# A change to a kernel

A Trainium2 kernel in raw Bass. Each change is traced through the code before it is run; then its result is given, and at the end why.

## The inputs

From the reference program:

~~~python
D_MODEL = 1024
BATCH = 1
SEQ = 256
DEPTH = 2
N_HEADS = 16
HEAD_DIM = D_MODEL // N_HEADS
Q_CHUNK = 64
NEG_INF = -1e30
LN_EPS = 1e-5
MOBA_BLOCK = 256
MOBA_TOPK = 3
NSA_KV_HEADS = 4
NSA_GROUP = N_HEADS // NSA_KV_HEADS
CMP_LEN = 32
CMP_STRIDE = 16
CMP_HIDDEN = 256
SLC_BLOCK = 64
SLC_TOPN = 16
SLC_LOCAL = 2
WINDOW = 512
REL_BUCKETS = 32
REL_MAX_DIST = 128
N_EXPERTS = 32
N_GROUPS = 8
EXPERTS_PER_GROUP = N_EXPERTS // N_GROUPS
TOP_K = 2
D_EXPERT = 512
MOE_BLOCK = 128
N_MOBA_LAYERS = (DEPTH + 1) // 2
N_NSA_LAYERS = DEPTH // 2
DEEPNORM_ALPHA = (2 * DEPTH) ** 0.25
DEEPNORM_BETA = (8 * DEPTH) ** -0.25
kernel_name = 'moba_nsa_deepnorm_grouped_moe'
_drawn_inputs = setup_inputs
def setup_inputs(seed: int = 0) -> dict:
    key = jax.random.key(seed)
    ks = jax.random.split(key, 20)
    nrm = lambda k, shape, s: jax.random.normal(k, shape, jnp.float32) * s
    HD = N_HEADS * HEAD_DIM
    d_in_nsa = HD + 6 * NSA_KV_HEADS * HEAD_DIM + 3 * N_HEADS
    return dict(
        x=nrm(ks[0], (BATCH, SEQ, D_MODEL), 1.0),
        rel_bias=nrm(ks[1], (REL_BUCKETS, N_HEADS), 0.5),
        router_w=nrm(ks[2], (D_MODEL, N_EXPERTS), D_MODEL ** -0.5),
        router_b=nrm(ks[3], (N_EXPERTS,), 0.01),
        ln_g=1.0 + nrm(ks[4], (DEPTH, 2, D_MODEL), 0.05),
        ln_b=nrm(ks[5], (DEPTH, 2, D_MODEL), 0.05),
        moba_w_in=nrm(ks[6], (N_MOBA_LAYERS, D_MODEL, 3 * HD), D_MODEL ** -0.5),
        moba_w_out=nrm(ks[7], (N_MOBA_LAYERS, HD, D_MODEL), DEEPNORM_BETA * HD ** -0.5),
        nsa_w_in=nrm(ks[8], (N_NSA_LAYERS, D_MODEL, d_in_nsa), D_MODEL ** -0.5),
        nsa_w_out=nrm(ks[9], (N_NSA_LAYERS, HD, D_MODEL), DEEPNORM_BETA * HD ** -0.5),
        nsa_pos_k=nrm(ks[10], (N_NSA_LAYERS, CMP_LEN, HEAD_DIM), 0.1),
        nsa_pos_v=nrm(ks[11], (N_NSA_LAYERS, CMP_LEN, HEAD_DIM), 0.1),
        nsa_ck_w1=nrm(ks[12], (N_NSA_LAYERS, CMP_LEN * HEAD_DIM, CMP_HIDDEN), (CMP_LEN * HEAD_DIM) ** -0.5),
        nsa_ck_w2=nrm(ks[13], (N_NSA_LAYERS, CMP_HIDDEN, HEAD_DIM), CMP_HIDDEN ** -0.5),
        nsa_cv_w1=nrm(ks[14], (N_NSA_LAYERS, CMP_LEN * HEAD_DIM, CMP_HIDDEN), (CMP_LEN * HEAD_DIM) ** -0.5),
        nsa_cv_w2=nrm(ks[15], (N_NSA_LAYERS, CMP_HIDDEN, HEAD_DIM), CMP_HIDDEN ** -0.5),
        moe_w_gate=nrm(ks[16], (DEPTH, N_EXPERTS, D_MODEL, D_EXPERT), D_MODEL ** -0.5),
        moe_w_up=nrm(ks[17], (DEPTH, N_EXPERTS, D_MODEL, D_EXPERT), D_MODEL ** -0.5),
        moe_w_down=nrm(ks[18], (DEPTH, N_EXPERTS, D_EXPERT, D_MODEL), DEEPNORM_BETA * D_EXPERT ** -0.5),
    )
def setup_inputs(seed=0):
    import zlib
    import numpy as np
    out = dict(_drawn_inputs(seed))
    spreads = {}
    factors = {'nsa_pos_k': 25.074, 'nsa_pos_v': 2.732}
    for name, (base, spread) in spreads.items():
        noise = np.random.default_rng([zlib.crc32(name.encode()), seed]).standard_normal(out[name].shape)
        drawn = base * np.exp(spread * noise) if base else spread * noise
        out[name] = __import__('jax').numpy.asarray(drawn.astype(out[name].dtype))
    for name, factor in factors.items():
        out[name] = (out[name] * factor).astype(out[name].dtype)
    return out
~~~

## The kernel

This version passes the check below. Parts that the changes do not touch are left out, as marked.

~~~python
from contextlib import ExitStack
import numpy as np
import concourse.bass as bass
from concourse import mybir
F32 = mybir.dt.float32
I32 = mybir.dt.int32
U32 = mybir.dt.uint32
ALU = mybir.AluOpType
ACT = mybir.ActivationFunctionType
AX = mybir.AxisListType.X
P = 128
D = 1024
SEQ = 256
NT = SEQ // P
KT = D // P
# ... lines 16 to 23 left out
E, EG, NG = 32, 4, 8
# ... lines 25 to 40 left out
def t5_buckets(n):
    exact = BUCKETS // 2
    nf = np.maximum(n, 1).astype(np.float32)
    large = exact + (np.log(nf / np.float32(exact)) / np.float32(np.log(MAX_DIST / exact))
                     * (BUCKETS - exact)).astype(np.int32)
    return np.where(n < exact, n, np.minimum(large, BUCKETS - 1))
def shape_tables():
    p = np.arange(P)
    cols = {}
    cols["ident"] = np.eye(P)
    cols["upto"] = (p[:, None] <= p[None, :]).astype(float)
    cols["ones"] = np.ones((P, P))
    cols["slot2"] = np.tile(np.arange(P), (P, 1))
    e = np.arange(E)
# ... lines 55 to 61 stand in the diff
    cols["unseen"] = np.where(seen, 0.0, NEG).reshape(P, -1)
    dist = np.arange(BIAS_W) - (P - 1)
    hot = np.zeros((P, BIAS_W))
    hot[t5_buckets(np.maximum(dist, 0)), np.arange(BIAS_W)] = dist >= 0
    hot[BUCKETS] = dist < 0
    cols["bucket"] = hot
    at, place = 0, {}
    for name, c in cols.items():
        place[name] = (at, at + c.shape[1])
        at += c.shape[1]
    return np.ascontiguousarray(np.concatenate(list(cols.values()), 1), dtype=np.float32), place
# ... lines 73 to 75 left out
def build(nc, x_in, rel_bias, router_w, router_b, ln_g, ln_b, moba_w_in, moba_w_out, nsa_w_in, nsa_w_out,
# ... lines 77 to 79 left out
    with ctx:
        def sb(name, shape, dt=F32):
            return ctx.enter_context(nc.sbuf_tensor(name, shape, dt))
# ... lines 83 to 86 left out
        ring = sb("ring", [P, NSLOT, SLOT])
        xs = sb("xs", [P, NT, D])
        acc = sb("acc", [P, NT, D])
        norm_w = sb("norm_w", [P, 2, D])
        bias = sb("bias", [P, HEADS, SEQ])
        xT = sb("xT", [P, KT, SEQ])
        work = sb("work", [P, 4 * 2048])
        tab = sb("tab", [P, place["bucket"][0]])
        softmax_area = sb("softmax_area", [P, SLOT])
        probs = softmax_area[:, 0:18 * P].rearrange("p (j k) -> p j k", k=3 * P)
        probsT = softmax_area[:, 18 * P:30 * P].rearrange("p (j k) -> p j k", k=3 * P)
        rel_w = sb("rel_w", [BUCKETS + 1, HEADS])
        router = sb("router", [P, (KT - 1) * E + P])
        router_bias = sb("router_bias", [P, E])
        logit_bias = sb("logit_bias", [P, E])
        norm_cols = sb("norm_cols", [P, 2, LAYERS, KT])
        pos_cols = sb("pos_cols", [P, 2, 16])
        nsa_area = sb("nsa_area", [P, SLOT // 2])
# ... lines 105 to 113 left out
        cmp_max = sb("cmp_max", [P, NT, HEADS])
        cmp_sum = sb("cmp_sum", [P, NT, HEADS])
        job_max = sb("job_max", [P, 3, 2, NT])
        job_sum = sb("job_sum", [P, 3, 2, NT])
        job_scale = sb("job_scale", [P, 3, 2, NT])
        stats = sb("stats", [P, NT, 12])
        moments = sb("moments", [P, NT, 2])
        rstd = sb("rstd", [P, NT])
# ... lines 122 to 127 stand in the diff
        ordered = sb("ordered", [P, NT, 2, E])
        crowd_key = sb("crowd_key", [P, 2, E])
        crowd_sorted = sb("crowd_sorted", [P, E])
        order = sb("order", [P, E], U32)
        expert_cap = sb("expert_cap", [P, E])
        crowded = sb("crowded", [P, 1])
        crowded_i = sb("crowded_i", [P, 1], I32)
        bank = [ctx.enter_context(nc.psum_tensor(f"bank{i}", [P, 512], F32)) for i in range(8)]
# ... lines 136 to 138 left out
        def table(name, n=P):
            a, b = place[name]
            return tab[0:n, a:b]
        ident = table("ident")
# ... lines 143 to 146 left out
        qT = work[:, 0:2048].rearrange("p (m q) -> p m q", q=SEQ)
        kT = work[:, 2048:4096].rearrange("p (m q) -> p m q", q=SEQ)
        v_tok = work[:, 4096:6144].rearrange("p (k n) -> p k n", k=NT)
        oT = work[:, 6144:8192].rearrange("p (m q) -> p m q", q=SEQ)
        HALF_K = KT // 2
        x_sums = [part.rearrange("p (t q) -> p t q", q=P) for part in
                  (acc[:, 0, 512:D], acc[:, 1, 512:D], work[:, 6144:6656], work[:, 6656:7168])]
        v_w_sums = [part.rearrange("p (t n) -> p t n", n=512) for part in
                    (softmax_area[:, 0:2048], softmax_area[:, 2048:4096], nsa_area[:, :])]
        nsa_kT = work[:, 2048:4096].rearrange("p (b k q) -> p b k q", b=2, k=KV)
        nsa_v = work[:, 4096:5120].rearrange("p (b k n) -> p b k n", b=2, k=NT)
        cmp_p = work[:, 5120:6144].rearrange("p (t h n) -> p t h n", t=NT, n=32)
        cmp_sT = work[:, 6144:7168].rearrange("p (b n) -> p b n", b=2)
        cmp_pT = acc[:, 0, :].rearrange("p (g q) -> p g q", g=KV)
        cmp_in = acc[:, :, :].rearrange("p t d -> p (t d)").rearrange("p (b l n) -> p b l n", b=2, l=16)
        xsP = acc[:, :, :].rearrange("p k (t d) -> p k t d", t=KT)
        total = xs
        xgT_wide = work[:, 2048:4096].rearrange("p (t s) -> p t s", s=GSLOTS)
        xgT_narrow = work[:, 2048:3072].rearrange("p (t s) -> p t s", s=P)
        y_slot = work[:, 4096:5120]
        silu = work[:, 5632:6144]
# ... lines 168 to 174 stand in the diff
        pick_wT_1 = work[:, 7808:8064].rearrange("p (t q) -> p t q", t=NT)
        hidT = work[:, 7296:7808].rearrange("p (m s) -> p m s", s=P)
        hidT_narrow = work[:, 7296:7552].rearrange("p (m s) -> p m s", s=2 * CAP_NARROW)
        pick = work[:, 5120:5632].rearrange("p (t s) -> p t s", t=NT)
        ov_xgT = xgT_narrow
        ov_yT = work[:, 0:1024].rearrange("p (t s) -> p t s", s=P)
        ov_pick = pick[:, :, 0:P]
        router_t = router[:, 0:KT * E].rearrange("p (t n) -> p t n", t=KT)
        router_tmp = work[:, 7808:8064].rearrange("p (t n) -> p t n", t=KT)
        router_red = work[:, 8064:8128]
        small = work[:, 6656:6784].rearrange("p (k t g) -> p k t g", t=NT, g=NG)
        def cols(w, c):
# ... lines 187 to 189 left out
        moba_uses = [cols(moba_w_in[0], c) for c in (0, 2, 4, 5, 1, 3)] + [rows(moba_w_out[0], c) for c in (0, 1)]
        cmp_w1 = [w[0].rearrange("(l p) n -> p l n", p=P) for w in (nsa_ck_w1, nsa_cv_w1)]
        nsa_uses = ([cols(nsa_w_in[0], c) for c in (2, 0, 1)] + cmp_w1 + [cols(nsa_w_in[0], c) for c in (3, 4)]
# ... lines 193 to 202 left out
        spare_parts = {SPARE_SLOTS[0]: [work[:, 0:2048], xT[:, :, :].rearrange("p t q -> p (t q)")],
                       SPARE_SLOTS[1]: [nsa_area[:, :], norm_w[:, :, :].rearrange("p w d -> p (w d)")]}
        split_parts = [work[:, 3072:4096], xs[:, :, :].rearrange("p t d -> p (t d)"), slot_views[BIAS_SLOT][:, 3 * D:4 * D]]
# ... lines 206 to 305 left out
        logits_ready, logits_shifted, logits_exp = sem("logits_ready"), sem("logits_shifted"), sem("logits_exp")
# ... lines 307 to 401 left out
        def _(sp):
            def ring_free(u):
                key = use_before[ring_order[u]]
                if key:
                    sp.wait_ge(*freed(key))
            def load_fixed(l, n, src):
# ... lines 408 to 410 left out
                sp.dma_start(dst, src).then_inc(loaded[slot_no(u)], 16)
# ... lines 412 to 418 left out
            def load_use(l, i, j, experts):
                kind, e = PAIR_USES[j]
                u = ring_use["pair", l, i, j]
                if i == PAIRS - 1 and kind == "down":
                    ring_free(u)
                    dst, src = slot_for(kind, slot_no(u)), weights_of(l, kind, experts[e])
                    sp.dma_start(dst[:, 0:FT // 2, :], src[:, 0:FT // 2, :]).then_inc(last_half, 16)
                    seconds.append((u, dst, src))
                    if e == 1:
                        for u, dst, src in seconds:
                            sp.dma_start(dst[:, FT // 2:FT, :], src[:, FT // 2:FT, :]).then_inc(loaded[slot_no(u)], 16)
# ... lines 430 to 434 left out
                if before == ("pair", l, 1, 5):
                    (shared, shared_dst, shared_src), = shared_quarter
                    sp.wait_ge(down_done[l], downs_through(1))
                    sp.dma_start(shared_dst[:, 6:KT, :], shared_src[:, 6:KT, :]).then_inc(loaded[slot_no(shared)], 16)
                    shared_quarter.clear()
                cuts = refill_cuts(before)
                if len(cuts) > 2:
                    _, _, i_before, j_before = before
                    in_parts.append((u, dst, src))
                    if j_before % 2:
                        for n in range(1, len(cuts)):
                            for u, dst, src in in_parts:
                                if ring_order[u][2:] == (1, 5) and n == 1:
                                    continue
                                if n + 1 < len(cuts):
                                    sp.wait_ge(part_done, 7 * l + parts_done(i_before, j_before, n))
# ... lines 451 to 457 left out
                                sp.dma_start(part, src[:, x:y, :]).then_inc(loaded[slot_no(u)], 16)
# ... lines 459 to 461 left out
                sp.dma_start(dst, src).then_inc(loaded[slot_no(u)], 16)
            def load_spare(l, j, half):
# ... lines 464 to 466 left out
                sp.dma_start(spare_parts[s][half].rearrange("p (t n) -> p t n", t=KT // 2),
                             weights_of(l, kind, 2 + e)[:, at, :]).then_inc(loaded[s], 16)
            def load_bias_slot(l, a, b, part):
                u = ring_use["pair", l, 0, 4]
                sp.dma_start(part.rearrange("p (t n) -> p t n", t=b - a), weights_of(l, "down", 0)[:, a:b, :]).then_inc(loaded[slot_no(u)], 16)
            def load_split(l, n):
                part = split_parts[n]
                a, b = ((0, 1), (1, FT - 1), (FT - 1, FT))[n]
                sp.dma_start(part.rearrange("p (t n) -> p t n", t=b - a), weights_of(l, "down", 2)[:, a:b, :]).then_inc(loaded[SPLIT_SLOT], 16)
            def load_first_quarter(l):
                u = ring_use["pair", l, 1, 5]
                sp.wait_ge(part_done, 7 * l + 1)
                sp.dma_start(slot_for("down", slot_no(u))[:, 0:1, :], weights_of(l, "down", 3)[:, 0:1, :]).then_inc(loaded[slot_no(u)], 16)
            def load_experts(l):
                for j in range(4):
                    load_use(l, 0, j, (0, 1))
                sp.wait_ge(scores_read[l], len(job_pairs[l]))
                load_bias_slot(l, 0, FT - 1, slot_views[BIAS_SLOT][:, 0:3 * D])
                load_spare(l, 2, 0)
                load_split(l, 0)
                load_split(l, 2)
                load_use(l, 0, 5, (0, 1))
                load_bias_slot(l, FT - 1, FT, y_slot)
                load_spare(l, 3, 0)
                for j in range(2):
# ... lines 492 to 498 stand in the diff
                load_first_quarter(l)
                load_use(l, 1, 5, (2, 3))
                sp.wait_ge(order_ready, 4 * (l + 1))
                for i in range(FIXED // 2, PAIRS):
                    n = sorted_at(i)
                    experts = [sp.value_load(order[0:1, n + e:n + e + 1], min_val=0, max_val=E - 1) for e in range(2)]
                    for j in range(USES_PER_PAIR):
                        load_use(l, i, j, experts)
            for tt in range(NT):
                sp.dma_start(xs[:, tt, :], x_in[0, tt * P:(tt + 1) * P, :]).then_inc(x_loaded[tt], 16)
            for l, uses in enumerate((moba_uses, nsa_uses)):
                for n, src in enumerate(uses):
                    if l and n == 6:
                        sp.wait_ge(dist_stored, 16)
                        sp.wait_ge(*freed(bias_before))
                        sp.dma_start(bias[:, :, :], dist_windows()).then_inc(bias_reloaded, 16)
# ... lines 515 to 517 left out
                    for k, (a, b) in enumerate(FIRST_PARTS):
                        sp.dma_start(ring[:, 0, :].rearrange("p (t n) -> p t n", t=KT)[:, a:b, :], src[:, a:b, :]).then_inc(first_loaded[k], 16)
                load_experts(l)
                sp.wait_ge(flag_ready, l + 1)
                flag = sp.value_load(crowded_i[0:1, 0:1], min_val=0, max_val=1)
                with sp.If(flag > 0):
                    for j in range(USES_PER_PAIR):
                        sp.wait_ge(*pair_freed(l, j, PAIRS - 1))
                    with sp.Fori(0, E) as e:
                        sp.wait_ge(ov_pe[l], e * OV_PE + 1)
                        for s, kind in enumerate(("gate", "up", "down")):
                            sp.dma_start(slot_for(kind, s), weights_of(l, kind, e)).then_inc(ov_loaded[l], 16)
                    sp.wait_ge(ov_pe[l], E * OV_PE + 1)
                with sp.Else():
                    sp.nop()
            for tt in range(NT):
                for k, part in enumerate(last_parts(1, tt)):
                    sp.wait_ge(normed_tiles, norm_tiles(1, 1, tt) + k)
                    sp.dma_start(out[0, tt * P:(tt + 1) * P, part], xs[:, tt, part]).then_inc(stored, 16)
            sp.wait_ge(stored, 16 * (NT + 1))
        @block.gpsimd
        def _(pool):
# ... lines 540 to 542 left out
            nc.gpsimd.memset(router[:, KT * E:], 0.0).then_inc(pads_ready, 1)
            pool.wait_ge(first_loaded[1], 16)
            pool.dma_start(router[:, 0:KT * E].rearrange("p (t n) -> p t n", t=KT),
# ... lines 546 to 572 left out
            def scale_probs(l):
                for s in range(len(job_pairs[l])):
                    pool.wait_ge(scale_ready[l], s + 1)
                    pr = probs[:, 2 * (s % 3) + 1, 0:P]
                    nc.gpsimd.tensor_scalar(pr, pr, job_scale[:, s % 3, 1, 0:1], None, ALU.mult).then_inc(probs_pool[l], 1)
# ... lines 578 to 580 left out
                    n = sorted_at(at // 2) + at % 2
                    e = pool.value_load(order[0:1, n:n + 1], min_val=0, max_val=E - 1)
                    nc.gpsimd.tensor_copy(ordered[:, :, :, at:at + 1],
                                          assigned[:, :, :, bass.ds(e, 1)]).then_inc(ordered_ready, 1)
            load_norm(0)
            for l in range(LAYERS):
                if l:
                    nc.gpsimd.memset(cmp_in[:, :, :, KV * N_CMP:], 0.0).then_inc(pads_ready, 1)
                scale_probs(l)
# ... lines 590 to 596 stand in the diff
        @block.tensor
        def _(pe):
            mm, tr = nc.tensor.matmul, nc.tensor.transpose
            def arrived(l, n):
                u = ring_use["fixed", l, n, 0]
                pe.wait_ge(loaded[slot_no(u)], loads_through(u))
            def transpose_x(n, tt, of=xs):
                after(pe, xT_copied, 2 * (NT * n + tt))
# ... lines 605 to 615 left out
            def project_T(l, g, w, lhs_cols):
                proj_bank_free(l, g)
                for n, pick_cols in enumerate(lhs_cols):
                    for t in range(KT):
                        last = mm(bank[g % 2][:, n * SEQ:(n + 1) * SEQ], pick_cols(w, t), xT[:, t, :],
                                  start=(t == 0), stop=(t == KT - 1))
                return last
            def project_tok(l, g, w, tt, width=512):
                proj_bank_free(l, g)
                for t in range(KT):
                    last = mm(bank[g % 2][:, 0:width], xT[:, t, tt * P:(tt + 1) * P], w[:, t, 0:width],
# ... lines 627 to 630 left out
            def attention(l, job, project, compressed=None, transpose_cmp=None):
                n_steps = len(job_pairs[l])
                for s in range(n_steps + 3):
                    if s < n_steps:
# ... lines 635 to 639 left out
                        for a in range(2):
                            mm(bank[2 + a][:, 0:P], both[a]["q"][:, 0:P], both[a]["k"][:, 0:P], start=True, stop=True)
                        for a in range(2):
                            last = mm(bank[2 + a][:, P:3 * P], both[a]["q"][:, P:SEQ], both[a]["k"], start=True, stop=True)
# ... lines 644 to 666 left out
                    if 0 <= s - 3:
# ... lines 668 to 683 left out
                        for a in range(2):
                            mm(ps[a][:, 0:SEQ], both[a]["v"](0), pt[a][:, 0:SEQ], start=br == 0 and not compressed, stop=False)
                        for a in range(2):
                            last = mm(ps[a][:, P:SEQ], both[a]["v"](1), pt[a][:, SEQ:3 * P], start=False, stop=final)
# ... lines 688 to 690 left out
            def out_product(l, m, tt, n):
                return mm(bank[2 * tt + n][:, :], oT[:, m, tt * P:(tt + 1) * P], out_weights(l, m)[:, n * 512:(n + 1) * 512],
# ... lines 693 to 718 left out
            def sum_router(l, b):
                pe.wait_ge(router_sums, l + 1)
                mm(bank[b][:, 0:2 * E], table("ones"), router_red, start=True, stop=True).then_inc(router_psum, 1)
            def spread_row(l, r):
                if r == 0:
                    pe.wait_ge(rows_loaded, 32 * (l + 1))
                at = slice(32 * r, 32 * r + 1)
                mm(bank[2][:, :], table("ones")[at, :], norm_rows[at, :], start=True, stop=True).then_inc(row_psum, 1)
                pe.wait_ge(row_copied, len(ROW_PAIRS) * l + r + 1)
            def keep_warm(n, width=512):
                for _ in range(n):
                    mm(bank[2][:, 0:width], ident, tab[:, 0:width], start=True, stop=True)
# ... lines 731 to 737 stand in the diff
                pe.wait_ge(small_loaded, SMALL_LOADS)
                pe.wait_ge(pads_ready, 2)
                xT_here(2 * l + 1, 0)
# ... lines 741 to 750 stand in the diff
                mm(bank[7][:, E:2 * E], table("ones"), chosen[:, 0, :], start=False, stop=True).then_inc(ranks_ready, 1)
                mm(bank[4][:, 0:E], table("ones"), chosen[:, 0, :], start=True, stop=False)
                mm(bank[4][:, 0:E], table("ones"), chosen[:, 1, :], start=False, stop=True).then_inc(ranks_ready, 1)
            SPREAD_BANKS = [4, 0, 1, 7]
            def acc_to_psum(l):
                pe.wait_ge(acc_added[l], 4 * (PAIRS - 1))
                pe.wait_ge(pickwT_ready[l], PAIRS)
                for k, b in enumerate(LAST_BANKS):
                    tt, n = divmod(k, 2)
                    mm(bank[b][:, :], ident, total[:, tt, n * 512:(n + 1) * 512], start=True, stop=False)
            def gather(l, g, part, halves=(0, 1)):
                if part == 0 and 0 in halves:
                    if g == 0:
                        keep_warm(1, 256)
# ... lines 765 to 767 left out
                for half in halves:
# ... lines 769 to 778 left out
                    for n in range(2):
                        t = 4 * part + 2 * half + n
                        for tt in range(NT):
                            last = mm(bank[b][:, n * slots:(n + 1) * slots], xsP[:, tt, t, :], pick[:, tt, 0:slots],
# ... lines 783 to 798 left out
            def gate_up(l, i):
                at, cap = slots_of(i)
                for k, done, free in ((0, gate_done, silu_ready), (1, up_done, hid_ready)):
# ... lines 802 to 811 left out
                    for t in range(KT):
                        if k == 0 and t in (0, 2, 4, 6):
                            pe.wait_ge(xg_act[l] if t in (2, 6) else xg_dve[l], 2 * group_of[i] + 1 + t // 4)
                        for part in range(parts):
                            for e in range(2):
                                row = 64 * part + cap * e
                                last = mm(bank[2 + k][row:row + cap, 0:width], xgT_of(group_of[i])[:, t, at + e * cap:at + (e + 1) * cap],
# ... lines 819 to 822 left out
            def transpose_hidden(l, i):
# ... lines 824 to 828 left out
                else:
                    for m in range(FT):
                        for half in range(2):
                            at = slice(64 * half, 64 * half + 64)
                            last = mm(bank[4][at, m * 64:(m + 1) * 64], hid[at, m:FF // 2:FT], ident[at, at], start=True, stop=True)
# ... lines 834 to 841 left out
            def down(l, i):
# ... lines 843 to 849 left out
                if i < 2:
                    for m in range(FT):
                        for n in range(2):
                            for e in range(2):
                                last = mm(bank[5 + n][e * CAP_WIDE:(e + 1) * CAP_WIDE, :], hidT[:, m, e * CAP_WIDE:(e + 1) * CAP_WIDE],
# ... lines 855 to 860 left out
                if i in WIDE_PAIRS:
                    for n in range(2):
                        for m in range(FT):
                            for e in range(2):
                                last = mm(bank[5 + n][e * CAP_WIDE:(e + 1) * CAP_WIDE, :], hidT[:, m, e * CAP_WIDE:(e + 1) * CAP_WIDE],
# ... lines 866 to 868 left out
                for m in range(FT):
                    if i == PAIRS - 1 and m == FT // 2:
                        keep_warm(LAYERS - l)
                        w = [weights(l, i, 4 + e) for e in range(2)]
                    for n in range(2):
                        for e in range(2):
                            row = 64 * n + CAP_NARROW * e
                            last = mm(bank[5][row:row + CAP_NARROW, :],
# ... lines 877 to 879 left out
            def spread(l, i):
# ... lines 881 to 885 left out
                for k, b in enumerate(SPREAD_BANKS if i < PAIRS - 1 else LAST_BANKS):
                    tt, n = divmod(k, 2)
                    if i in WIDE_PAIRS:
                        mm(bank[b][:, :], picksT(i)[:, tt, :], y_slot[:, n * 512:(n + 1) * 512], start=True, stop=True).then_inc(spread_ready[l], 1)
                    else:
                        rows_n = slice(64 * n, 64 * (n + 1))
                        mm(bank[b][:, :], pick_wT[rows_n, tt, :], y_slot[rows_n, 0:512],
                           start=i < PAIRS - 1, stop=True).then_inc(spread_ready[l], 1)
            def experts(l):
# ... lines 895 to 933 left out
                if l + 1 < LAYERS:
                    keep_warm(4)
# ... lines 936 to 1045 left out
            mm(bank[6][0:HEADS, 0:BIAS_W], rel_w[:, :], bucket_rows, start=True, stop=True).then_inc(dist_ready, 1)
# ... lines 1047 to 1097 left out
            def first_tiles(tt, g):
                w = nsa_slot(slot8, 0)
                for n in range(2):
                    for t in range(KT):
                        last = mm(bank[g][:, n * SEQ + tt * P:n * SEQ + (tt + 1) * P], tile_cols(2 * g + n)(w, t),
                                  xT[:, t, tt * P:(tt + 1) * P], start=(t == 0), stop=(t == KT - 1))
# ... lines 1104 to 1125 left out
            for lp in range(16):
                for b in range(2):
                    last = mm(bank[2][CMP_ROWS * b:CMP_ROWS * (b + 1), 0:CMP_HID], cmp_in[:, b, lp, :], nsa_slot(slot16, 3 + b)[:, lp, :],
# ... lines 1129 to 1137 left out
            for f in range(2):
                for hp in (0, DH):
                    mm(bank[4][hp:hp + DH, 0:P], cmp_w2[:, 0, f, :], cmp_hidT[:, f, :], start=(f == 0), stop=(f == 1))
            for hkv in range(KV):
                at = CMP_ROWS + hkv * N_CMP
                for f in range(2):
                    for g in range(GROUP):
                        last = mm(bank[5][32 * g:32 * g + N_CMP, hkv * DH:(hkv + 1) * DH],
# ... lines 1146 to 1151 left out
            for hkv in range(KV):
                for g in range(GROUP):
                    half = slice(DH * (g % 2), DH * (g % 2) + DH)
                    last = mm(bank[2 + hkv // 2][32 * g:32 * g + 32, hkv % 2 * SEQ:(hkv % 2 + 1) * SEQ],
# ... lines 1156 to 1181 left out
            def compressed(h, ps):
                hkv, g = divmod(h, GROUP)
                at = slice(32 * g, 32 * g + N_CMP)
                return mm(ps, cmp_val[at, hkv, :], cmp_pT[at, hkv, :], start=True, stop=False)
# ... lines 1186 to 1191 left out
        def _(dve):
            v = nc.vector
            links = [0]
            def link(ins):
                links[0] += 1
                ins.then_inc(dve_chain, 1)
                dve.wait_ge(dve_chain, links[0])
            def softmax_steps(l, scale):
                n_steps = len(job_pairs[l])
                def scale_job(j):
                    dve.wait_ge(exp_ready[l], j + 1)
                    ins = v.reciprocal(job_scale[:, j % 3, :, :], job_sum[:, j % 3, :, :])
                    if scale:
                        link(ins)
                        ins = v.tensor_tensor(job_scale[:, j % 3, :, :], job_scale[:, j % 3, :, :], scale(*job_pairs[l][j]), ALU.mult)
                    ins.then_inc(scale_ready[l], 1)
                    dve.wait_ge(scale_ready[l], j + 1)
                    for a, tt, x, y in ((0, 0, 0, P), (0, 1, P, 3 * P), (1, 1, P, 3 * P)):
                        pr = probs[:, 2 * (j % 3) + a, x:y]
                        last = v.tensor_scalar(pr, pr, job_scale[:, j % 3, a, tt:tt + 1], None, ALU.mult)
                    last.then_inc(probs_dve[l], 1)
                for s in range(n_steps + 4):
# ... lines 1214 to 1217 left out
                    if s < n_steps:
# ... lines 1219 to 1221 left out
                        for a in range(2):
                            for tt, (x, y) in enumerate(((0, P), (P, 3 * P))):
                                last = v.tensor_tensor_reduce(
                                    out=probs[:, 2 * (s % 3) + a, x:y], in0=bank[2 + a][:, x:y], in1=bias_for(2 * m + a, tt),
                                    scale=1.0, scalar=-3e38, op0=ALU.add, op1=ALU.max, accum_out=job_max[:, s % 3, a, tt:tt + 1])
                        last.then_inc(scores_read[l], 1)
                        dve.wait_ge(scores_read[l], s + 1)
                        v.tensor_scalar(job_max[:, s % 3, :, :], job_max[:, s % 3, :, :], -1.0, None, ALU.mult).then_inc(max_ready[l], 1)
# ... lines 1230 to 1246 left out
            def add_piece(l, tt, n):
                dve.wait_ge(mix_ready, 4 * l + (1 if tt == 0 else 3 + n))
                part = slice(n * 512, (n + 1) * 512)
                v.scalar_tensor_tensor(acc[:, tt, part], xs[:, tt, part], ALPHA, bank[2 * tt + n][:, :], ALU.mult, ALU.add).then_inc(mix_added, 1)
            def count_half(tt, n):
                return v.bn_stats(stats[:, tt, 6 * n:6 * n + 6], acc[:, tt, n * 512:(n + 1) * 512])
            def variance(tt):
                link(v.bn_aggr(moments[:, tt, :], stats[:, tt, :]))
                v.tensor_scalar(rstd[:, tt:tt + 1], moments[:, tt, 1:2], EPS, None, ALU.add).then_inc(var_ready, 1)
            def fold_router(l):
                def cols_of(w):
                    return norm_cols[:, w, l, :].unsqueeze(2).to_broadcast([P, KT, E])
# ... lines 1259 to 1261 left out
                link(v.tensor_tensor(router_tmp, router_t, cols_of(1), ALU.mult))
                link(v.tensor_reduce(router_red[:, E:2 * E], over_t(router_tmp), AX, ALU.add))
                link(v.tensor_tensor(router_t, router_t, cols_of(0), ALU.mult))
                v.tensor_reduce(router_red[:, 0:E], over_t(router_t), AX, ALU.add).then_inc(router_sums, 1)
            def centre_router(l, b):
                dve.wait_ge(router_psum, l + 1)
                v.tensor_tensor(logit_bias[:, :], router_bias[:, :], bank[b][:, E:2 * E], ALU.add)
                v.scalar_tensor_tensor(router_t, bank[b][:, 0:E].unsqueeze(1).to_broadcast([P, KT, E]), -1.0 / D, router_t,
                                       ALU.mult, ALU.add).then_inc(router_ready, 1)
            def norm_tile(l, n, tt):
                k = norm_tiles(l, n, tt)
                dve.wait_ge(norm_loaded, 32 * (l + 1))
                v.scalar_tensor_tensor(xs[:, tt, :], acc[:, tt, :], moments[:, tt, 0:1], norm_w[:, 0, :], ALU.subtract, ALU.mult)
                dve.wait_ge(std_ready, k)
                link(v.reciprocal(rstd[:, tt:tt + 1], rstd[:, tt:tt + 1]))
                v.scalar_tensor_tensor(xs[:, tt, :], xs[:, tt, :], rstd[:, tt:tt + 1], norm_w[:, 1, :], ALU.mult, ALU.add).then_inc(normed_tiles, 1)
            def attention_norm(l):
                for tt in range(NT):
                    for n in range(2):
                        add_piece(l, tt, n)
                        dve.wait_ge(mix_added, 4 * l + 2 * tt + n + 1)
                        last = count_half(tt, n)
                    link(last)
                    variance(tt)
                    norm_tile(l, 0, tt)
            def route_tokens(l):
# ... lines 1288 to 1337 stand in the diff
                v.tensor_tensor(pick[:, :, 0:slots_in(g)].rearrange("p t (e s) -> p t e s", s=cap),
                                table("slot2")[:, 1:1 + cap].unsqueeze(1).unsqueeze(1).to_broadcast([P, NT, 2 * n, cap]),
                                slots[:, :, 2 * first:2 * (first + n)].unsqueeze(3).to_broadcast([P, NT, 2 * n, cap]),
                                ALU.is_equal).then_inc(pick_ready[l], 1)
            def crowding(l):
                counts = bank[4][:, 0:E]
                dve.wait_ge(ranks_ready, 2 * l + 2)
                key, rest = crowd_key[:, 0, :], crowd_key[:, 1, :]
                link(v.tensor_tensor(key, counts, table("count_unit"), ALU.mult))
                link(v.tensor_tensor(key, key, table("expert"), ALU.add))
                for r in range(4):
# ... lines 1349 to 1351 left out
                    if r < 3:
                        link(v.match_replace(rest, eight, key if r == 0 else rest, -1.0))
                fewest = crowd_sorted[:, 2 * len(WIDE_PAIRS) - FIXED - 1:2 * len(WIDE_PAIRS) - FIXED]
                link(v.tensor_scalar(expert_cap[:, :], key, fewest, float(CAP_WIDE - CAP_NARROW), ALU.is_ge, ALU.mult))
                link(v.tensor_tensor(expert_cap[:, :], expert_cap[:, :], table("least_cap"), ALU.add))
                link(v.tensor_tensor(rest, counts, expert_cap[:, :], ALU.subtract))
                link(v.tensor_reduce(crowded[:, :], rest, AX, ALU.max))
                link(v.tensor_scalar(crowded[:, :], crowded[:, :], 0.0, None, ALU.is_gt))
                v.tensor_copy(crowded_i[:, :], crowded[:, :]).then_inc(flag_ready, 1)
            def experts(l):
                def hidden(i):
# ... lines 1363 to 1365 left out
                    v.tensor_tensor(hid[:, 0:n], silu[:, 0:n], bank[3][:, 0:n], ALU.mult).then_inc(hid_ready[l], 1)
                def add(i):
                    after(dve, acc_added[l], 4 * i)
                    for k, b in enumerate((4, 0, 1, 7)):
# ... lines 1370 to 1372 left out
                        if i == 0:
                            token = xsP[:, tt, :, n * 64:(n + 1) * 64].rearrange("p t d -> p d t")
                            v.scalar_tensor_tensor(c.rearrange("p (d t) -> p d t", t=KT), token, ALPHA,
                                                   bank[b][:, :].rearrange("p (d t) -> p d t", t=KT), ALU.mult, ALU.add).then_inc(acc_added[l], 1)
                            continue
                        v.tensor_tensor(c, c, bank[b][:, :], ALU.add).then_inc(acc_added[l], 1)
# ... lines 1379 to 1386 left out
                def weigh(i):
                    at, cap = slots_of(i)
                    ws = weight if i < FIXED // 2 else ordered[:, :, 1, :]
# ... lines 1390 to 1393 left out
                    for again in range(1 if i in WIDE_PAIRS else 2):
                        last = v.tensor_tensor(pick_w[:, :, 64 * again:64 * again + 2 * cap].rearrange("p t (e s) -> p t e s", s=cap),
                                               pick[:, :, at:at + 2 * cap].rearrange("p t (e s) -> p t e s", s=cap),
                                               ws[:, :, 2 * i:2 * i + 2].unsqueeze(3).to_broadcast([P, NT, 2, cap]), ALU.mult)
# ... lines 1398 to 1408 left out
                for i in range(PAIRS):
# ... lines 1410 to 1417 left out
                    if i == PAIRS - 1:
                        add(i - 1)
                    if i == 2:
                        add(0)
# ... lines 1422 to 1429 left out
                    if i < PAIRS - 1:
                        add(i - 1)
# ... lines 1432 to 1442 left out
            def overflow(l):
                with dve.If(flag[l] > 0):
# ... lines 1445 to 1449 left out
                    with dve.Fori(0, E) as e:
                        for r in range(2):
# ... lines 1452 to 1455 left out
                            v.scalar_tensor_tensor(route[:, 6, :, :], slot_of, -float(P * r + 1), expert_cap[:, :].unsqueeze(1).to_broadcast([P, NT, E]),
                                                   ALU.add, ALU.subtract).then_inc(ov_dve[l], 1)
                            dve.wait_ge(ov_dve[l], n + 1)
                            v.tensor_tensor(ov_pick, table("slot2").unsqueeze(1).to_broadcast([P, NT, P]),
                                            route[:, 6, :, bass.ds(e, 1)].to_broadcast([P, NT, P]), ALU.is_equal).then_inc(ov_chain[l], 1)
                            dve.wait_ge(ov_chain[l], e * 2 + r + 1)
                            v.tensor_tensor(pick_w, ov_pick, weight[:, :, bass.ds(e, 1)].to_broadcast([P, NT, P]),
                                            ALU.mult).then_inc(ov_dve[l], 1)
# ... lines 1464 to 1467 left out
                            v.tensor_tensor(hid, silu, bank[3][:, :], ALU.mult).then_inc(ov_dve[l], 1)
# ... lines 1469 to 1472 left out
                            for tt in range(NT):
                                for c in range(2):
                                    a = total[:, tt, c * 512:(c + 1) * 512]
                                    last = v.tensor_tensor(a, a, bank[6 * (1 - tt) + c][:, :], ALU.add)
# ... lines 1477 to 1486 left out
            def expert_norm(l):
                for tt in range(NT):
# ... lines 1489 to 1494 left out
                    else:
                        dve.wait_ge(act_stats, ACT_STATS * (l + 1))
                        v.scalar_tensor_tensor(rstd[:, 1:2], squares[:, 0:1], EPS, squares[:, 1:2], ALU.add, ALU.add).then_inc(var_ready, 1)
                    k = norm_tiles(l, 1, tt)
                    dve.wait_ge(row_copied, len(ROW_PAIRS) * (l + 1))
                    for n in range(2):
                        part = slice(n * 512, (n + 1) * 512)
                        v.scalar_tensor_tensor(acc[:, tt, part], bank[LAST_BANKS[2 * tt + n]][:, :],
                                               neg_mean[:, 2:3] if tt else moments[:, tt, 0:1],
                                               norm_w[:, 0, part], ALU.add if tt else ALU.subtract, ALU.mult)
                    dve.wait_ge(std_ready, k)
                    link(v.reciprocal(rstd[:, tt:tt + 1], rstd[:, tt:tt + 1]))
# ... lines 1507 to 1512 stand in the diff
                              bank[FIRST_BANKS[tt] + 1][:, :].rearrange("p (t q) -> p t q", q=P)).then_inc(xT_copied, 1)
            def moba_copy(g):
                hh, kind = divmod(g // 2, 2)
                dve.wait_ge(proj_ready[0], g + 1)
                if kind == 0:
                    ins = v.tensor_scalar(qT[:, 4 * hh:4 * hh + 2, :].rearrange("p m q -> p (m q)"), bank[0][:, :], DH ** -0.5, None, ALU.mult)
                else:
                    ins = v.tensor_copy(kT[:, 4 * hh:4 * hh + 2, :].rearrange("p m q -> p (m q)"), bank[0][:, :])
# ... lines 1521 to 1524 left out
            def add_x_blocks():
                dve.wait_ge(xT_copied, 2 * NT)
                x11, x12, x21, x22 = [xT[:, HALF_K * k:HALF_K * (k + 1), tt * P:(tt + 1) * P] for tt in range(NT) for k in range(2)]
                v.tensor_tensor(x_sums[2], x11, x21, ALU.subtract)
                link(v.tensor_tensor(x_sums[0], x21, x22, ALU.add))
# ... lines 1530 to 1543 left out
            def add_values():
                def add(out, value, b, values_added):
                    after(dve, v_added, values_added)
                    v.tensor_tensor(out, value, bank[b][:, :], ALU.add).then_inc(v_added, 1)
# ... lines 1548 to 1550 left out
                add(c22, c11, 5, 0)
                add(c11, c11, 1, 0)
                add(c21, c22, 4, 1)
                dve.wait_ge(v_psum, 3)
                add(c12, c22, 0, 1)
                dve.wait_ge(v_psum, 4)
                add(c21, c21, 1, 3)
                add(c22, c12, 1, 4)
                dve.wait_ge(v_psum, 5)
                add(c12, c12, 5, 4)
# ... lines 1561 to 1572 left out
            def nsa_copy(g):
# ... lines 1574 to 1576 left out
                elif g < 7:
                    c = g // 2 - 2
                    ins = v.tensor_scalar(qT[:, 4 * c + 2:4 * c + 4, :].rearrange("p m q -> p (m q)"), bank[0][:, :], DH ** -0.5, None, ALU.mult)
# ... lines 1580 to 1584 left out
            link(v.tensor_scalar(gates[:, :, :], gates[:, :, :], 1.0, None, ALU.add))
# ... lines 1586 to 1591 left out
            for b in range(2):
                last = v.tensor_tensor(cin[:, b, :, :], cin[:, b, :, :], pos_cols[:, b, :].unsqueeze(2).to_broadcast([P, 16, KV * N_CMP]), ALU.add)
# ... lines 1594 to 1608 left out
            for tt in range(NT):
                unseen = table("unseen")[:, 16 * tt:16 * tt + N_CMP].unsqueeze(1).to_broadcast([P, HEADS, N_CMP])
                link(v.tensor_tensor(cp[:, tt, :, :], bank[6 + tt][:, :].rearrange("p (h n) -> p h n", n=32)[:, :, 0:N_CMP], unseen, ALU.add))
            link(v.tensor_reduce(cmp_max[:, :, :], cp, AX, ALU.max))
            v.tensor_tensor(cp, cp, cmp_max[:, :, :].unsqueeze(3).to_broadcast([P, NT, HEADS, N_CMP]), ALU.subtract).then_inc(cs_centred, 1)
            dve.wait_ge(cs_exp, 1)
            link(v.tensor_reduce(cmp_sum[:, :, :], cp, AX, ALU.add))
            link(v.reciprocal(cmp_sum[:, :, :], cmp_sum[:, :, :]))
            gate3 = gates[:, :, :].rearrange("p t (h b) -> p t h b", b=3)
            link(v.tensor_tensor(cmp_sum[:, :, :], cmp_sum[:, :, :], gate3[:, :, :, 0], ALU.mult))
            for tt in range(NT):
                seen_tt = table("seen")[:, 16 * tt:16 * tt + N_CMP].unsqueeze(1).to_broadcast([P, HEADS, N_CMP])
                link(v.tensor_tensor(cp[:, tt, :, :], cp[:, tt, :, :], seen_tt, ALU.mult))
            v.tensor_tensor(cp, cp, cmp_sum[:, :, :].unsqueeze(3).to_broadcast([P, NT, HEADS, N_CMP]), ALU.mult).then_inc(cp_ready, 1)
# ... lines 1623 to 1630 left out
        def _(act):
            s_ = nc.scalar
            act.dma_start(tab[:, 0:P], tables[:, 0:P]).then_inc(ident_loaded, 16)
            def xT_copy(n, tt):
                for half in range(2):
                    act.wait_ge(xT_ready, 2 * (NT * n + tt) + half + 1)
                    s_.copy(xT[:, 4 * half:4 * half + 4, tt * P:(tt + 1) * P],
                            bank[4 + half][:, :].rearrange("p (t q) -> p t q", q=P)).then_inc(xT_copied, 1)
            def softmax_steps(l):
                n_steps = len(job_pairs[l])
                for s in range(n_steps + 2):
# ... lines 1642 to 1644 left out
                    if s < n_steps:
                        act.wait_ge(max_ready[l], s + 1)
                        for a in range(2):
                            for tt, (x, y) in enumerate(((0, P), (P, 3 * P))):
                                pr = probs[:, 2 * (s % 3) + a, x:y]
                                last = s_.activation(pr, pr, ACT.Exp, bias=job_max[:, s % 3, a, tt:tt + 1],
# ... lines 1651 to 1675 left out
            def norm(l, n):
                for tt in range(NT):
# ... lines 1678 to 1684 left out
                    s_.activation(rstd[:, tt:tt + 1], rstd[:, tt:tt + 1], ACT.Sqrt).then_inc(std_ready, 1)
# ... lines 1686 to 1692 left out
            def route_tokens(l):
                act.wait_ge(logits_shifted, l + 1)
                s_.activation(route[:, 0, :, :], route[:, 0, :, :], ACT.Exp).then_inc(logits_exp, 1)
# ... lines 1696 to 1850 left out
~~~

## The check

Each version is built for the chip and then run in the instruction-level simulator with its race detector on. The run must end, and the outputs must be finite and agree with the reference within bounds. A version can fail by a data race, a semaphore race, a deadlock, NaN or inf, wrong values, a read of memory that it has not written, or a refusal by the build. The simulator fills memory that was never written with NaN and refuses most reads of bytes that still belong to an earlier tile.

## Change 1, to the kernel above

~~~diff
--- before.py
+++ after.py
@@ -55,7 +55,6 @@
     cols["count_unit"] = np.tile(np.where(e < FIXED, 0, E), (P, 1))
     cols["expert"] = np.tile(e, (P, 1))
     cols["least_cap"] = np.tile(np.where(e < FIXED, CAP_WIDE, CAP_NARROW), (P, 1))
-    cols["first8"] = np.tile(NG - np.arange(NG), (P, 1))
     q = np.arange(NT)[None, :, None] * P + p[:, None, None]
     seen = np.arange(16)[None, None, :] * CMP_STRIDE + CMP_LEN - 1 <= q
     cols["seen"] = seen.reshape(P, -1)
@@ -122,6 +121,7 @@
         neg_mean = sb("neg_mean", [P, 5])
         squares = sb("squares", [P, 2])
         one = sb("one", [P, 8, NT])
+        best_group = sb("best_group", [P, NT, NG])
         chosen = sb("chosen", [P, NT, E])
         assigned = sb("assigned", [P, NT, 2, E])
         slot_of, weight = assigned[:, :, 0, :], assigned[:, :, 1, :]
@@ -168,7 +168,7 @@
         hid = silu
         route = work[:, 6144:6656].rearrange("p (k t e) -> p k t e", t=NT, e=E)
         pair_sum = work[:, 7552:7600].rearrange("p (t g k) -> p t g k", t=NT, k=3)
-        pair_max = work[:, 7600:7632].rearrange("p (k t g) -> p k t g", k=2, t=NT)
+        pair_max = work[:, 7600:7632].rearrange("p (t g k) -> p t g k", t=NT, k=2)
         best8 = work[:, 7632:7648].rearrange("p (t k) -> p t k", t=NT)
         pick_w = work[:, 6784:7040].rearrange("p (t s) -> p t s", t=NT)
         pick_wT = work[:, 7040:7296].rearrange("p (t q) -> p t q", t=NT)
@@ -492,7 +492,7 @@
                     load_use(l, 1, j, (2, 3))
                 sp.wait_ge(normed_tiles, norm_tiles(l, 0, NT - 1))
                 load_spare(l, 3, 1)
-                sp.wait_ge(logits_ready, l + 1)
+                sp.wait_ge(logits_ready, NT * (l + 1))
                 load_spare(l, 2, 1)
                 sp.wait_ge(xsP_ready, NT * (l + 1))
                 load_split(l, 1)
@@ -590,7 +590,7 @@
                 order_columns(l)
                 load_norm_rows(l)
                 if l + 1 < LAYERS:
-                    pool.wait_ge(logits_ready, l + 1)
+                    pool.wait_ge(logits_ready, NT * (l + 1))
                     pool.dma_start(router_t, router_w.rearrange("(p t) n -> p t n", t=KT)).then_inc(small_loaded, 16)
                     load_nsa()
                     load_norm(l + 1)
@@ -731,7 +731,7 @@
             def route_tokens(l):
                 def logits(tt, a, b):
                     for t in range(a, b):
-                        last = mm(bank[6][:, tt * P:(tt + 1) * P], xT[:, t, tt * P:(tt + 1) * P], router[:, t * E:t * E + P],
+                        last = mm(bank[6 + tt][:, 0:P], xT[:, t, tt * P:(tt + 1) * P], router[:, t * E:t * E + P],
                                   start=(t == 0), stop=(t == KT - 1))
                     return last
                 pe.wait_ge(router_ready, l + 1)
@@ -741,10 +741,10 @@
                 logits(0, 0, KT // 2)
                 pe.wait_ge(mix_added, 4 * l + 4)
                 transpose_x(2 * l + 1, 1, acc)
-                logits(0, KT // 2, KT)
+                logits(0, KT // 2, KT).then_inc(logits_ready, 1)
                 xT_here(2 * l + 1, 1)
                 logits(1, 0, KT).then_inc(logits_ready, 1)
-                keep_warm(5)
+                keep_warm(4)
                 pe.wait_ge(chosen_ready, l + 1)
                 both = chosen[:, :, :].rearrange("p t e -> p (t e)")
                 mm(bank[7][:, 0:2 * E], table("upto"), both, start=True, stop=False)
@@ -1288,50 +1288,43 @@
                 def wide(x):
                     return x.unsqueeze(2).to_broadcast([P, NT, E])
                 pr = route[:, 0, :, :]
-                dve.wait_ge(logits_ready, l + 1)
                 for tt in range(NT):
-                    last = v.scalar_tensor_tensor(pr[:, tt, :], bank[6][:, tt * P:tt * P + E], rstd[:, tt:tt + 1], logit_bias[:, :],
+                    dve.wait_ge(logits_ready, NT * l + tt + 1)
+                    last = v.scalar_tensor_tensor(pr[:, tt, :], bank[6 + tt][:, 0:E], rstd[:, tt:tt + 1], logit_bias[:, :],
                                                   ALU.mult, ALU.add)
                 link(last)
                 link(v.tensor_reduce(one[:, 0, :], pr, AX, ALU.max))
                 v.tensor_tensor(pr, pr, wide(one[:, 0, :]), ALU.subtract).then_inc(logits_shifted, 1)
                 dve.wait_ge(logits_exp, l + 1)
                 g4 = pr.rearrange("p t (g e) -> p t g e", e=EG)
-                for a in range(2):
-                    v.tensor_tensor(pair_sum[:, :, :, a], g4[:, :, :, 2 * a], g4[:, :, :, 2 * a + 1], ALU.add)
-                    last = v.tensor_tensor(pair_max[:, a, :, :], g4[:, :, :, 2 * a], g4[:, :, :, 2 * a + 1], ALU.max)
-                link(last)
-                link(v.tensor_tensor(pair_sum[:, :, :, 2], pair_max[:, 0, :, :], pair_max[:, 1, :, :], ALU.add))
+                v.tensor_tensor(pair_sum[:, :, :, 0:2], g4[:, :, :, 0::2], g4[:, :, :, 1::2], ALU.add)
+                link(v.tensor_tensor(pair_max, g4[:, :, :, 0::2], g4[:, :, :, 1::2], ALU.max))
+                link(v.tensor_tensor(pair_sum[:, :, :, 2], pair_max[:, :, :, 0], pair_max[:, :, :, 1], ALU.add))
                 link(v.tensor_reduce(small[:, 0, :, :], pair_sum, AX, ALU.max))
-                link(v.tensor_reduce(one[:, 3, :], small[:, 0, :, :], AX, ALU.max))
+                link(v.tensor_reduce(best_group[:, :, 0], small[:, 0, :, :], AX, ALU.max))
                 for tt in range(NT):
-                    last = v.scalar_tensor_tensor(small[:, 1, tt, :], small[:, 0, tt, :], one[:, 3, tt:tt + 1], table("first8"),
-                                                  ALU.is_equal, ALU.mult)
-                link(last)
-                link(v.tensor_reduce(one[:, 4, :], small[:, 1, :, :], AX, ALU.max))
-                for tt in range(NT):
-                    last = v.tensor_scalar(small[:, 2, tt, :], small[:, 1, tt, :], one[:, 4, tt:tt + 1], -4.0, ALU.is_lt, ALU.mult)
+                    last = v.match_replace(small[:, 1, tt, :], best_group[:, tt, :], small[:, 0, tt, :], 100.0)
                 link(last)
                 cand = route[:, 1, :, :]
-                link(v.tensor_tensor(cand.rearrange("p t (g e) -> p t g e", e=EG), g4,
-                                     small[:, 2, :, :].unsqueeze(3).to_broadcast([P, NT, NG, EG]), ALU.add))
+                link(v.scalar_tensor_tensor(cand.rearrange("p t (g e) -> p t g e", e=EG),
+                                            small[:, 1, :, :].unsqueeze(3).to_broadcast([P, NT, NG, EG]), -100.0, g4, ALU.add, ALU.add))
                 for tt in range(NT):
                     last = v.max(best8[:, tt, :], cand[:, tt, :])
                 link(last)
-                v.tensor_tensor(one[:, 6, :], best8[:, :, 0], best8[:, :, 1], ALU.add)
                 link(v.memset(best8[:, :, 2:8], 9.0))
                 for tt in range(NT):
                     last = v.match_replace(route[:, 2, tt, :], best8[:, tt, :], cand[:, tt, :], -16.0)
                 link(last)
                 v.tensor_scalar(chosen[:, :, :], route[:, 2, :, :], -16.0, None, ALU.is_equal).then_inc(chosen_ready, 1)
+                link(v.tensor_tensor(one[:, 6, :], best8[:, :, 0], best8[:, :, 1], ALU.add))
                 link(v.reciprocal(one[:, 7, :], one[:, 6, :]))
                 dve.wait_ge(chosen_ready, l + 1)
-                link(v.tensor_tensor(route[:, 3, :, :], cand, chosen[:, :, :], ALU.mult))
-                link(v.tensor_tensor(weight, route[:, 3, :, :], wide(one[:, 7, :]), ALU.mult))
+                v.tensor_tensor(route[:, 3, :, :], cand, chosen[:, :, :], ALU.mult)
                 dve.wait_ge(ranks_ready, 2 * l + 1)
                 ranks = bank[7][:, 0:NT * E].rearrange("p (t e) -> p t e", e=E)
                 link(v.tensor_tensor(slot_of, ranks, chosen[:, :, :], ALU.mult))
                 choice(l, 0)
+                link(v.tensor_tensor(weight, route[:, 3, :, :], wide(one[:, 7, :]), ALU.mult))
             def choice(l, g):
                 first, n, cap = GROUPS[g]
                 slots = slot_of if first + n <= FIXED // 2 else ordered[:, :, 0, :]
@@ -1507,6 +1500,7 @@
                     for part in last_parts(l, tt):
                         v.scalar_tensor_tensor(xs[:, tt, part], acc[:, tt, part], rstd[:, tt:tt + 1], norm_w[:, 1, part],
                                                ALU.mult, ALU.add).then_inc(normed_tiles, 1)
+            link(v.memset(best_group[:, :, :], 9.0))
             for tt in range(NT):
                 dve.wait_ge(xT_ready, 2 * tt + 2)
                 v.tensor_copy(xT[:, 4:8, tt * P:(tt + 1) * P],
~~~

### Trace

1. Hunks in order.
   - Table `first8` is dropped.
   - `best_group` is added, [P, 2, 8] F32, 64 bytes per partition.
   - `pair_max` is re-laid from (k t g) to (t g k) over the same 32 columns.
   - SP and Pool waits on `logits_ready` become `NT * (l + 1)`.
   - The tile 1 logits move from bank 6 columns 128:256 to bank 7 columns 0:128. The tile 0 logits now also increment. `keep_warm` goes from 5 to 4.
   - In the DVE routing: a wait per tile, merged pair ops, `match_replace` for the group choice, a new `cand` formula, `one[:, 6]` moved, the link on `route[:, 3]` dropped, and `weight` moved behind `choice`.
   - A memset of `best_group` is added at the DVE top level.

2. Table. `tab` is sized by `place["bucket"][0]`, and both shrink by 8 columns. Does `keep_warm` still fit in `tab[:, 0:512]`? `ident`, `upto`, `ones` and `slot2` come first and are 128 columns each, so 512 are there unchanged. The only printed reads of `first8` are deleted. Space grows by 64 − 32 = 32 bytes per partition.

3. `logits_ready` counts. PE gives +1 after `logits(0, KT // 2, KT)` and +1 after `logits(1, 0, KT)`. Layer 0 reaches 1 and 2, layer 1 reaches 3 and 4. DVE waits for 1, 2 and then 3, 4. SP waits for 2 and then 4, and Pool, under `if l + 1 < LAYERS`, only for 2. Could SP overwrite `xT` (spare part, `load_spare(l, 2, 1)`) after only tile 0? No, because 2 needs the tile 1 group as well. Pool's refill of `router_t` needs 2 in layer 0, so all reads of the router weights are over. Both increments come from PE, whose matmuls complete in program order according to the Trainium skill's TensorE page, so no wait can be met by the wrong one.

4. Bank 7. Who may still use it when `logits(1)` writes? PE has passed `mix_added >= 4 * l + 4`, so all output products were made and read. The attention results that fed `oT`, whichever bank held them, were copied out before those products. The NSA compressed scores in banks 6 and 7 are read by DVE long before attention. The transposes of this phase use banks 4 and 5, by the ACT `xT_copy`. Afterwards PE writes ranks to `bank[7][:, 0:2 * E]` with `start=True`, but only after `chosen_ready`, which DVE raises after its logit read through a linked chain. That order is closed.

5. Overlap of DVE and PE. DVE reads bank 6 for tile 0 while PE may be filling bank 7 for tile 1. The Trainium skill's PSUM page makes a collision a matter of one bank and quadrant, and these are different banks. The old shared bank would have collided under the early read; the move removes that.

6. Early write of `pr[:, 0, :]`. `route` is `work[:, 6144:6656]`, the same bytes as `oT` rows 0 and 1. Can a product still read `oT`? The increment that admits DVE is on a matmul issued after the wait for all four `mix_added` of the layer, so the products are finished. `rstd[:, 0:1]` was finished by the linked reciprocal in `norm_tile`, and `logit_bias` precedes `router_ready`.

7. Pair ops. `g4[:, :, :, 0::2]` has shape [128, 2, 8, 2] with elements 0 and 2; `1::2` has 1 and 3. The outputs are e0+e1, e2+e3 and the two maxima. `pair_sum[..., 2]` adds the maxima, so the reduction over 3 is again the sum of a group's top two. The `pair_sum` write is unlinked, but the linked `pair_max` op follows it on the FIFO queue and its completion is waited for.

8. `best_group`. Columns 1 to 7 are set to 9.0 by the linked memset before any routing. Column 0 is rewritten in each layer by the linked reduction. Could 9.0 match a group score? Exponentials are at most 1, so a score is at most 2. `match_replace` takes 8 values and an 8-element row and puts 100.0 at one match, the first, as `first8` preferred on ties.

9. `cand`. For the chosen group, (100 − 100) + g4 = g4 exactly. For another, s − 100 + g4 lies between −100 and about −97. `max` therefore yields the chosen group's top two. `match_replace` then marks −16.0, which no other entry equals, so `chosen` has two ones per token. The unchosen products are zeros.

10. Shape of the `scalar_tensor_tensor` on `cand`: it is handed three free dims. The Trainium skill does not say how many this instruction holds. `g4` and `cand` are each 64 contiguous elements, and `small[:, 1]` is 16 contiguous elements with a repeat, so each operand collapses to at most two free dims, the rank that other calls in this kernel already use. Whether the builder collapses them is not printed; a small doubt remains.

11. `one[:, 6]` now follows the memset of `best8[:, :, 2:8]`, which leaves columns 0 and 1 alone. It is linked before the reciprocal, and the reciprocal is linked before `weight`.

12. `route[:, 3]` unlinked. Is it complete when `weight` reads it? The linked `slot_of` product comes after it on DVE, and its completion is awaited; `choice` also lies between. The VectorE page reports that one intervening op removes the stale read. Does anything started by `pick_ready` overwrite those columns? `pick` is 5120:5632, `silu` 5632:6144, `xgT` 2048:4096, `hidT` starts at 7296: none touches 6144:6656.

13. `weight` after `pick_ready`. Pool copies both halves of `assigned`; could it run before `weight` is written? The start of `order_columns` is left out. Its `value_load` of `order` needs the result of `crowding`. `crowding` cannot run before `route_tokens` on DVE, since it waits for ranks that need `chosen_ready`. Thus `order` is written after the linked `weight`. `weigh` is later on DVE itself.

14. Every order traced has a closing line. The riskiest new access is Pool's read of `weight`, now written behind `pick_ready`; `link(v.tensor_tensor(weight, ...` ahead of `crowding` closes it. The operand rank in step 10 and unseen lines are the residue. The forecast is that the version passes.

Verdict before the run: it passes the check (chance of passing: 85 in 100).

### Result

The version passed the check. It also gave the right result on a Trainium2 chip.

## Why change 1 passed

A near version failed with a data race:

~~~text
PsumBankConflict: PSUM bank conflict (core 0): DVE READ(bank6) and the earlier PE WRITE(bank6) both use PSUM bank 6, partitions 0-31, and nothing orders them: the earlier instruction is PE instruction #350 and engine DVE is only synchronized with PE instructions through #342.
Prior Instruction I-2819 :  PE Matmult out=[dt.float32@bank6_set+128:[[512, 128], [1, 128]]] in=[dt.float32@router_set+224:[[352, 128], [1, 128]], dt.float32@xT_set+1920:[[2048, 128], [1, 128]]] start_tensor_calc=False stop_tensor_calc=True tile_size=(128, 128) tile_position=(0, 0)  update:S[logits_ready]++1
[cut]
~~~

From that version to this one:

~~~diff
--- before.py
+++ after.py
@@ -732,5 +732,5 @@
                 def logits(tt, a, b):
                     for t in range(a, b):
-                        last = mm(bank[6][:, tt * P:(tt + 1) * P], xT[:, t, tt * P:(tt + 1) * P], router[:, t * E:t * E + P],
+                        last = mm(bank[6 + tt][:, 0:P], xT[:, t, tt * P:(tt + 1) * P], router[:, t * E:t * E + P],
                                   start=(t == 0), stop=(t == KT - 1))
                     return last
@@ -1291,5 +1291,5 @@
                 for tt in range(NT):
                     dve.wait_ge(logits_ready, NT * l + tt + 1)
-                    last = v.scalar_tensor_tensor(pr[:, tt, :], bank[6][:, tt * P:tt * P + E], rstd[:, tt:tt + 1], logit_bias[:, :],
+                    last = v.scalar_tensor_tensor(pr[:, tt, :], bank[6 + tt][:, 0:E], rstd[:, tt:tt + 1], logit_bias[:, :],
                                                   ALU.mult, ALU.add)
                 link(last)
~~~

The easiest place to break was DVE's new early read. `dve.wait_ge(logits_ready, NT * l + tt + 1)` admits it for tile 0 after one increment, while PE goes on to `logits(1, 0, KT)`. The two streams stay apart because PE writes tile tt into `bank[6 + tt][:, 0:P]` and DVE reads `bank[6 + tt][:, 0:E]`: tile 1 fills bank 7 while bank 6 is read.

The near version has the same counts but keeps both tiles in `bank[6]`, tile 1 at columns 128 to 255. Its message shows exactly that pair. The earlier write is I-2819, to `bank6_set+128`, the tile 1 matmul that carries the second increment. DVE reads bank 6, synchronized with PE only through #342. The write is #350, and 350 − 342 = 8 = KT, the length of the tile 1 group.

The columns read and written are disjoint, so the deciding rule is that of the message and of the Trainium skill's PSUM page: two engines must be ordered per bank and 32-partition quadrant, not per address. In the kernel before the change, `dve.wait_ge(logits_ready, l + 1)` followed both tiles, which protected the shared bank.

Bank 7's later reuse for the ranks waits on `chosen_ready`, which DVE raises after its logit reads.

The trace in hindsight. The forecast was right. Step 5 decided it: it named the overlap, and its words "The old shared bank would have collided under the early read" describe the near version's message. Step 13 rests partly on left-out lines, since the start of `order_columns` is not printed; step 4 leaves open which bank held the attention results. The result settles step 10's doubt: the build took the `scalar_tensor_tensor` on `cand`. It also bears out, for the checker, the late write of `weight` in step 13 and the dropped link in step 12; the chip run gave the right result.

To carry over. When a single wait over several tiles is split so that a VectorE read of PSUM starts while TensorE still writes a later tile, check that the tiles lie in different banks (or quadrants): disjoint columns of one bank do not suffice.
